# A change to a kernel

A Trainium2 kernel in raw Bass. Each change is traced through the code before it is run; then its result is given, and at the end why.

## The inputs

From the reference program:

~~~python
D_MODEL = 1024
BATCH = 1
SEQ = 512
DEPTH = 2
DA_HEADS = 4
DA_HEAD_DIM = 64
DA_V_DIM = 2 * DA_HEAD_DIM
DA_QK = 2 * DA_HEADS * DA_HEAD_DIM
DA_WIDTH = DA_HEADS * DA_V_DIM
DIL_GROUPS = ((128, 1), (512, 4), (2048, 16))
DB_HEADS = 8
DB_HEAD_DIM = 64
DB_WIDTH = DB_HEADS * DB_HEAD_DIM
N_BRANCH = 2
FFN_HIDDEN = -(-8 * D_MODEL // (3 * 256)) * 256
ROPE_THETA = 10000.0
Q_BLOCK = 128
NORM_EPS = 1e-6
SUBLN_EPS = 1e-5
NEG_INF = -1e30
IN_SIZES = [DA_QK, DA_QK, DA_WIDTH] + [DB_WIDTH] * (3 * len(DIL_GROUPS)) + [N_BRANCH * D_MODEL]
IN_COLS = sum(IN_SIZES)
CHUNK = 64
EPS = 1e-6
NEG_INF_2 = -1e30
N_MIXERS = 4
GROUP_W = D_MODEL // N_MIXERS
D_MIX = N_MIXERS * GROUP_W
HEAD_DIM = 64
POOL_WINDOWS = (2, 4, 8, 16)
N_POOL_GROUPS = len(POOL_WINDOWS)
POOL_GROUP = GROUP_W // N_POOL_GROUPS
CA_HEADS = GROUP_W // HEAD_DIM
CA_LEFT_CHUNKS = 8
CA_MAX_REL = 256
CA_REL_SIZE = CHUNK + CA_MAX_REL
SA_HEADS = GROUP_W // HEAD_DIM
IDX_HEADS = 8
IDX_DIM = 64
MLA_HEADS = 4
def setup_inputs(seed=0):
    out = dict(first_inputs(seed))
    for name, value in second_inputs(seed + 1).items():
        if name != "x":
            out[name + "_2"] = value
    return out
def setup_inputs(seed=0):
    import zlib
    import numpy as np
    out = dict(_drawn_inputs(seed))
    spreads = {}
    factors = {'t5_table_2': 6.379,
     'b_mod_2': 3.206,
     'g_mix_2': 5.669,
     'pool_scale_2': 5.902,
     'ca_rel_2': 6.601,
     'mla_g_cq_2': 8.0,
     'mla_g_ckv_2': 8.0,
     'mla_w_uq_2': 3.475,
     'g_group_2': 5.748,
     'g_ffn_2': 5.739}
    for name, (base, spread) in spreads.items():
        noise = np.random.default_rng([zlib.crc32(name.encode()), seed]).standard_normal(out[name].shape)
        drawn = base * np.exp(spread * noise) if base else spread * noise
        out[name] = jnp.asarray(drawn.astype(out[name].dtype))
    for name, factor in factors.items():
        out[name] = (out[name] * factor).astype(out[name].dtype)
    return out
~~~

## The kernel

This version passes the check below. Parts that the changes do not touch are left out, as marked.

~~~python
import math
from contextlib import ExitStack
import numpy as np
import concourse.bass as bass
from concourse import mybir
F32 = mybir.dt.float32
F32R = mybir.dt.float32r
ACT = mybir.ActivationFunctionType
ALU = mybir.AluOpType
AX = mybir.AxisListType.X
P = 128
DEPTH = 2
SEQ = 512
DM = 1024
KT = DM // P
TT = SEQ // P
FFN = 2816
FT = FFN // P
NEG = -1e30
FILL = -3.0e38
NORM_EPS, SUBLN_EPS = 1e-6, 1e-5
DA_HEADS, DL_PAIRS, DL = 4, 4, 4
# ... lines 23 to 26 left out
HEADS = 4
# ... lines 28 to 30 left out
SPAN = 2 * SEQ
TOEP = SEQ + SEQ - P
PADW = 16
RING = 4
CUTS = 2
MODS = 6 * DM // P
MW = 1536 + P
CH1_DA, CH1_DL, CH1_AB, CH1_WO, CH1_GU, CH1_DN, CH1 = 0, 16, 64, 72, 80, 124, 148
CH2_Z, CH2_WO, CH2_GU, CH2_DN, CH2 = 0, 22, 30, 74, 98
V1_MIXPRE, V1_MIXPOST, V1_FFNPRE, V1_FFNPOST, V1_SUBLN, V1_LINIT, V1_LAM, V1 = 0, 8, 16, 24, 32, 33, 35, 35 + 256
V2_BMOD, V2_GMIX, V2_POOL, V2_GCQ, V2_GCKV, V2_GGRP, V2_GFFN, V2 = 0, 48, 56, 58, 60, 61, 69, 77
class Ring:
    def __init__(self, full, read):
        self.full, self.read, self.n = full, read, len(full)
    def slot(self, u):
        return u % self.n
# ... lines 47 to 54 left out
        return self.read[u % self.n], self.turn(u, i, K) + 2
    def filled(self, u):
# ... lines 57 to 62 stand in the diff
        self.eng, self.sem, self.n, self.loop = eng, sem, 0, None
    def __call__(self, ins):
        self.n += 1
        ins.then_inc(self.sem, 1)
        value = self.n
        if self.loop is not None:
            i, K = self.loop
            value = i * K + self.n
        until(self.eng, self.sem, value)
    def enter(self, i, K):
        self.loop, self.before = (i, K), self.n
    def leave(self, times):
# ... lines 75 to 80 stand in the diff
    ctx = ExitStack()
    with ctx:
        def sb(name, shape, where=ctx, dtype=F32):
            return where.enter_context(nc.sbuf_tensor(name, shape, dtype))
# ... lines 85 to 88 left out
        def sem(name):
            return ctx.enter_context(nc.semaphore(name))
# ... lines 91 to 99 left out
        T_full, T_read = sems("T_full", 2), sems("T_read", 2)
        vec_in = sem("vec_in")
# ... lines 102 to 116 stand in the diff
        nb_full = sem("nb_full")
        p_full = sem("p_full")
# ... lines 119 to 121 left out
        sg_full, mg_full = sem("sg_full"), sem("mg_full")
        tmp_full = sem("tmp_full")
        dve_did, act_did, pool_did = sem("dve_did"), sem("act_did"), sem("pool_did")
        ca_in, tab_in = sem("ca_in"), sem("tab_in")
        z_full, z2_full = sem("z_full"), sem("z2_full")
        relu_used = sem("relu_used")
# ... lines 128 to 135 stand in the diff
        psG = ctx.enter_context(nc.psum_tensor("psG", [P, 2, 512], F32))
        psS = ctx.enter_context(nc.psum_tensor("psS", [P, 2, 1024], F32))
        psT = ctx.enter_context(nc.psum_tensor("psT", [P, 2, 512], F32))
        xT = sb("xT", [P, KT, SEQ])
        at_h = region("h_words", 2 * KT * SEQ, ctx)
        hHi, hLo = at_h("hHi", 0, KT, SEQ, dtype=F32R), at_h("hLo", KT * SEQ, KT, SEQ, dtype=F32R)
# ... lines 142 to 144 left out
        tick = sb("tick", [P, 4])
        ident, ones = sb("ident", [P, P]), sb("ones", [P, P])
        eps = sb("eps", [P, 2])
        sq = sb("sq", [P, 2, SEQ])
        rms, rstd = sb("rms", [P, SEQ]), sb("rstd", [P, SEQ])
        tmp = sb("tmp", [P, 2, SEQ])
        acc, square = sq[:, 0, :], sq[:, 1, :]
        def add_square(dve, did, src):
            did(dve.tensor_tensor(square, src, src, ALU.mult))
            did(dve.tensor_tensor(acc, acc, square, ALU.add))
        e_rows = nc.dram_tensor("e_rows", (1 + DEPTH, HEADS, SPAN), F32, kind="Internal").ap()
# ... lines 156 to 212 stand in the diff
        weights_1, weights_2 = (t["w"][n:n + DEPTH * ch].rearrange("(l c) p k m -> l c p k m", l=DEPTH)
                                for n, ch in ((0, CH1), (DEPTH * CH1, CH2)))
        def next_loads(sp, first, total=None):
# ... lines 216 to 229 left out
        def load_chunk(sp, w, l, c, at=None):
            sp.dma_start(wring[:, c % RING, :, :], w[l, c if at is None else at]).then_inc(w_full[c % RING], 16)
        def next_chunks(sp, w, l, c, times, also=None):
# ... lines 233 to 264 left out
        def gemm(pe, u, c, rhs, kts, i=None, Ku=0, Kc=0, start=True, stop=True, ready=None):
            pe.wait_ge(w_cut[c % CUTS], c // CUTS + 1 if i is None else i * (Kc // CUTS) + (c // CUTS + 1))
            if start:
                pe.wait_ge(*G.is_free(u, i, Ku))
# ... lines 269 to 275 stand in the diff
            mm.then_inc(G.filled(u) if stop else w_used, 1)
        def tiles(a, first=0):
            return lambda j: a[:, first + j, :]
        def high_act(act, n0, src, hi, n, ready, done):
            for j in range(n):
                act.wait_ge(ready, n0 + j + 1)
# ... lines 282 to 289 stand in the diff
                pe.wait_ge(sq_full, q0 + j + 1)
                mm = pe.matmul(psT[:, T.slot(tt), :], ones[:, :], sq[:, (q0 + j) % 2, :], start=(j == 0), stop=(j == n - 1))
                if j < n - 1:
                    mm.then_inc(sq_used, 1)
            mm.then_inc(T.filled(tt), 1)
# ... lines 295 to 297 left out
        def norm_act_squares(act, st, tt, src, n, ready=None):
            for j in range(n):
                if ready is not None:
                    ready(j)
                old = st.n - 2
                if old >= 0:
                    if old in st.ends:
                        act.wait_ge(*T.is_full(st.ends[old]))
                    else:
                        act.wait_ge(sq_used, old + 1 - len([e for e in st.ends if e < old]))
                act.activation(sq[:, st.n % 2, :], src(j), ACT.Square).then_inc(sq_full, 1)
# ... lines 309 to 316 stand in the diff
            act.wait_ge(*T.is_full(tt))
            act.activation(rms[:, :], psT[:, T.slot(tt), :], ACT.Sqrt, bias=eps[:, e:e + 1], scale=1.0 / width).then_inc(rms_full, 1)
        def norm_dve(dve, tt, r):
            dve.wait_ge(rms_full, r + 1)
            dve.reciprocal(rstd[:, :], rms[:, :]).then_inc(T.emptied(tt), 1)
            dve.wait_ge(*T.is_read(tt))
        blk = ExitStack()
        HID = FT * SEQ
        at = region("words1", 2 * HID + 4096, blk)
# ... lines 326 to 332 left out
        PT = at("PT", 17408, 2048)
        oaT, obT = at("oaT", 19456, DA_HEADS, SEQ), at("obT", 21504, DL_PAIRS, SEQ)
# ... lines 335 to 341 stand in the diff
        vT, rot, sl = sq, tmp, tmp
        ropec, ropes = sb("ropec", [P, SEQ], blk), sb("ropes", [P, SEQ], blk)
        vec, bmod = sb("vec", [P, V1], blk), sb("bmod", [P, MODS], blk)
# ... lines 345 to 353 left out
        GK_DA, TK_DA, GK_DL = 6, 6, 16
        g_Q0, g_DA = 0, 3
        d_GATE, d_VT, d_Q, d_K, d_OUT, d_V = range(GK_DA)
        g_DL = g_DA + (DA_HEADS - 1) * GK_DA + 3
        g_AB = g_DL + DL_PAIRS * GK_DL
        g_WO = g_AB + 2 * KT
        g_GU = g_WO + KT
        g_DN = g_GU + 2 * FT
        t_N1 = 0
# ... lines 363 to 386 stand in the diff
                @block.sync
                def _(sp):
                    w = weights_1
                    sp.dma_start(vec[:, :], t["v1"][l]).then_inc(vec_in, 16)
                    for s in w_full:
                        sp.sem_inc(s, 16)
# ... lines 393 to 412 left out
                @block.tensor
# ... lines 414 to 422 stand in the diff
                        def scores(n):
# ... lines 424 to 475 left out
                    with pe.Fori(0, DL_PAIRS) as i:
# ... lines 477 to 524 left out
                        for n in range(UK + 3):
# ... lines 526 to 533 left out
                            if n >= 3:
# ... lines 535 to 557 stand in the diff
                    credits(act, T)
                    act.sem_inc(w_high, CUTS)
# ... lines 560 to 563 left out
                    def rope_turn(slot, ps, n):
                        act.wait_ge(rot_free, n)
                        for a, b in ((0, 1), (1, 0), (2, 3), (3, 2)):
                            ins = act.activation(rot[32 * a:32 * a + 32, slot, :], ps[32 * b:32 * b + 32, :], ACT.Copy,
# ... lines 568 to 693 left out
                    with act.Fori(0, 2) as i:
                        for j in range(4):
                            act.wait_ge(mg_full, i * 4 + j + 1)
                            act.activation(sgs[:, j % 2, 0, :], gates[:, i * 4 + j, :], ACT.Sigmoid)
                            act.activation(sgs[:, j % 2, 1, :], gates[:, i * 4 + (KT + j), :], ACT.Sigmoid).then_inc(sg_full, 1)
                            follow(act, CH1_AB + j, g_AB + 2 * j + 1, i, 4, 8)
# ... lines 700 to 706 stand in the diff
                    act.activation(cb[:, :], cb[:, :], ACT.Silu).then_inc(cb_full, 1)
                    with act.Fori(0, FT // 2) as i:
                        for j in range(2):
                            act.wait_ge(hid_full, i * 2 + j + 1)
                            act.wait_ge(*G.is_full(g_GU + 2 * j, i, 4))
                            act.activation(sl[:, j, :], psG[:, G.slot(g_GU + 2 * j), :], ACT.Silu).then_inc(G.emptied(g_GU + 2 * j), 1)
# ... lines 713 to 716 left out
                    next_high(act, 0)
# ... lines 718 to 732 stand in the diff
                        pool.sem_inc(s, 1)
                    rest_pool(pool, 0, lambda j: tmp[:, j % 2, :], tiles(hHi), tiles(hLo), KT, h_high, h_full)
# ... lines 735 to 745 stand in the diff
                    credits(dve, G)
                    credits(dve, S)
                    dve.sem_inc(rot_free, 2)
                    dve.sem_inc(mg_full, 2)
                    dve.sem_inc(hid_full, 2)
                    dve.wait_ge(vec_in, 16)
                    lam = vec[:, V1_LAM:V1_LAM + 256].rearrange("p (n d) -> p n d", n=4)
                    for j in range(2):
                        did(dve.tensor_tensor(lamj[:, :], lam[:, 2 * j, :], lam[:, 2 * j + 1, :], ALU.mult))
                        ins = dve.reduce_sum(small[:, j:j + 1], lamj[:, :], AX)
                        if j:
                            ins.then_inc(lam_e, 1)
# ... lines 758 to 770 stand in the diff
                    did(dve.tensor_tensor(small[:, 5:6], small[:, 4:5], vec[:, V1_LINIT:V1_LINIT + 1], ALU.subtract))
                    neg_lam, sub_g = small[:, 5:6], small[:, 8:9]
                    def rope_add(slot, ps, emptied, n_rots, o, classes):
                        until(dve, rot_full, n_rots)
                        dve.tensor_tensor(rot[:, slot, :], rot[:, slot, :], ropes[:, :], ALU.mult)
                        ins = dve.scalar_tensor_tensor(ra[:, :], ps, QSCALE[slot], ropec[:, :], ALU.mult, ALU.mult)
# ... lines 777 to 864 left out
                    with dve.Fori(0, 2) as i:
                        did.enter(i, 8)
                        for j in range(4):
                            until(dve, sg_full, i * 4 + j + 1)
                            for b in range(2):
                                u = g_AB + 2 * j + b
                                until(dve, *G.is_full(u, i, 8))
                                dve.tensor_tensor(t2[:, b, :], psG[:, G.slot(u), :], sgs[:, j % 2, b, :], ALU.mult).then_inc(G.emptied(u), 1)
# ... lines 873 to 875 left out
                            did(dve.tensor_tensor(t2[:, 0, :], t2[:, 0, :], t2[:, 1, :], ALU.add))
                            did(dve.tensor_copy(hHi[:, k, :], t2[:, 0, :]))
# ... lines 878 to 886 stand in the diff
                    def branch(g0, tt, r, gain, x0, buf, last=False):
                        did(dve.memset(acc, 0.0))
                        with dve.Fori(0, 2) as i:
                            did.enter(i, 8)
                            for j in range(4):
                                until(dve, *G.is_full(g0 + j, i, 4))
                                dve.tensor_copy(buf[:, i * 4 + j, :], psG[:, G.slot(g0 + j), :]).then_inc(G.emptied(g0 + j), 1)
                                until(dve, *G.is_read(g0 + j, i, 4))
                                add_square(dve, did, buf[:, i * 4 + j, :])
# ... lines 896 to 914 stand in the diff
                        dve.tensor_tensor_reduce(modw[:, j % 2, :], modw[:, j % 2, :], cb[:, :], 1.0, 0.0, ALU.mult, ALU.add,
# ... lines 916 to 934 left out
                        modulate(n)
# ... lines 936 to 942 stand in the diff
            dump(nc, ctx, xT, out)
            return
        blk = ExitStack()
        at = region("words2", 2 * HID + 4608, blk)
# ... lines 947 to 961 left out
        yT = at_h("yT", KT * SEQ, KT, SEQ)
        x_out = at_h("x_out", 0, KT, SEQ)
        gfin, vec2 = sb("gfin", [P, KT], blk), sb("vec2", [P, V2], blk)
        modc, gains = sb("modc", [P, MODS], blk), sb("gains", [P, 2, KT], blk)
# ... lines 966 to 972 left out
        gz = {name: g_Z + n for n, name in enumerate(z_order)}
# ... lines 974 to 977 left out
        g_WO2 = g_O + 6
        g_GU2 = g_WO2 + KT
# ... lines 980 to 982 left out
        idx = [(qt, hp) for qt in range(1, TT) for hp in range(IDX_HEADS // 2)]
        NI = len(idx)
# ... lines 985 to 990 stand in the diff
        with nc.Block() as block:
            @block.sync
            def _(sp):
                for dst, src in ((gfin, "g_final"), (c16, "rope16c"), (s16, "rope16s")):
                    sp.dma_start(dst[:, :], t[src]).then_inc(fin_a, 16)
                sp.dma_start(inv_n[:, :, :], t["inv_n"]).then_inc(fin_a, 16)
                sp.wait_ge(fin_a, 64)
            @block.vector
            def _(dve):
                dve.memset(T_causal[:, :], 0.0).then_inc(fin_c, 1)
                dve.wait_ge(fin_c, 1)
                dve.memset(T_causal[0:CHUNK, SEQ - CHUNK:SEQ], NEG)
        with nc.Fori(0, DEPTH) as l:
            with nc.Block() as block:
# ... lines 1005 to 1013 stand in the diff
                    sp.wait_ge(scr, 32 * DEPTH)
                    sp.dma_start(T_ca[:, :, :], skewed(l + 1)).then_inc(ca_in, 16)
                    sp.wait_ge(d_full, 2)
                    sp.dma_start(T_t5[:, :, :], skewed(0)).then_inc(tab_in, 16)
                    next_chunks(sp, w, l, 6 * RING, CH2 // RING - 6)
                    for c in range(CH2 - CH2 % RING, CH2):
                        sp.wait_ge(w_cut[c % CUTS], (c - RING) // CUTS + 1)
                        load_chunk(sp, w, l, c)
                    next_loads(sp, l * CH2 + (DEPTH * CH1 + CH2), CH2)
                @block.tensor
# ... lines 1024 to 1030 stand in the diff
                        if n == 0:
                            pe.wait_ge(*G.is_read(gz[6]))
                            pe.wait_ge(*G.is_read(gz[5]))
# ... lines 1034 to 1038 left out
                    for name in z_order:
                        if isinstance(name, str):
# ... lines 1041 to 1043 left out
                            pe.wait_ge(*G.is_free(u))
                            for c in range(TT):
# ... lines 1046 to 1052 stand in the diff
                        if 9 <= name < 9 + NI:
                            index_scores(name - 9)
# ... lines 1055 to 1125 left out
                            values(n - 4)
                    for j in range(4):
# ... lines 1128 to 1144 stand in the diff
                    credits(act, T)
# ... lines 1146 to 1152 stand in the diff
                        act.activation(o, psG[:, G.slot(u), :] if s is None else s, ACT.Copy, scale=scale).then_inc(G.emptied(u), 1)
                    act.sem_inc(w_high, CUTS)
# ... lines 1155 to 1285 left out
                def _(dve):
# ... lines 1287 to 1289 left out
                    dve.wait_ge(vec_in, 16)
                    dve.sem_inc(hid_full, 2)
# ... lines 1292 to 1304 stand in the diff
                        if n == 0:
                            dve.wait_ge(*G.is_read(gz["v7"]))
# ... lines 1307 to 1309 left out
                        for b in range(2):
                            r, w = relu[:, n % 2, b, 0:nk], iws[:, qt, 2 * hp + b:2 * hp + b + 1]
                            if hp == 0 and b == 0:
                                ins = dve.tensor_scalar(o, r, w, None, ALU.mult)
                            else:
                                ins = dve.scalar_tensor_tensor(o, r, w, o, ALU.mult, ALU.add)
# ... lines 1316 to 1400 left out
                    for j in range(4):
                        norm_dve(dve, t_GN + j, 3 + j)
# ... lines 1403 to 1408 stand in the diff
                            did.enter(i, 8)
                            for j in range(4):
                                until(dve, *G.is_full(g0 + j, i, 4))
                                xk = xT[:, i * 4 + j, :]
                                dve.scalar_tensor_tensor(xk, psG[:, G.slot(g0 + j), :], modc[:, bass.ds(i * 4 + (col + j), 1)], xk,
                                                         ALU.mult, ALU.add).then_inc(G.emptied(g0 + j), 1)
                                until(dve, *G.is_read(g0 + j, i, 4))
                                add_square(dve, did, xk)
# ... lines 1417 to 1423 stand in the diff
                            g, u = g_GU2 + 2 * j, g_GU2 + 2 * j + 1
                            until(dve, *G.is_read(g, i, 4))
                            until(dve, *G.is_full(u, i, 4))
                            dve.tensor_tensor(tmp[:, j, :], tmp[:, j, :], psG[:, G.slot(u), :], ALU.mult).then_inc(G.emptied(u), 1)
# ... lines 1428 to 1434 left out
        with nc.Block() as block:
            @block.scalar
            def _(act):
                credits(act, T)
# ... lines 1439 to 1445 stand in the diff
                    for a in range(TT):
                        mm = pe.transpose(psG[:, k % 2, a * P:(a + 1) * P], x_out[:, k, a * P:(a + 1) * P], ident[:, :])
                    mm.then_inc(G.filled(k), 1)
            @block.vector
            def _(dve):
                credits(dve, G)
                norm_dve(dve, 0, 0)
                for k in range(KT):
                    dve.scalar_tensor_tensor(x_out[:, k, :], xT[:, k, :], gfin[:, k:k + 1], rstd[:, :], ALU.mult, ALU.mult).then_inc(h_full, 1)
                for k in range(KT):
                    dve.wait_ge(*G.is_full(k))
                    dve.tensor_copy(o_sb[:, :, k * P:(k + 1) * P], psG[:, k % 2, :].rearrange("p (a d) -> p a d", a=TT)).then_inc(G.emptied(k), 1)
            @block.sync
            def _(sp):
                for k in (KT - 2, KT - 1):
                    sp.wait_ge(*G.is_read(k))
                sp.dma_start(out.rearrange("(a p) d -> p a d", p=P), o_sb[:, :, :]).then_inc(out_sem, 16)
                sp.wait_ge(out_sem, 16)
# ... lines 1464 to 1484 left out
    t5_pick = (np.arange(32)[:, None] == bucket[None, :]).astype(f)
    ridx = np.clip(-rel, -(CHUNK - 1), 256) + CHUNK - 1
    ca_pick = np.zeros((3 * P, SPAN), f)
# ... lines 1488 to 1499 left out
    part = w[:, cols] if not isinstance(cols, int) else w[:, cols:cols + P]
# ... lines 1501 to 1512 left out
        def put(part, k0=0):
# ... lines 1514 to 1542 left out
        for at, name in ((V1_MIXPRE, "norm_mix_pre"), (V1_MIXPOST, "norm_mix_post"), (V1_FFNPRE, "norm_ffn_pre"),
                         (V1_FFNPOST, "norm_ffn_post"), (V1_SUBLN, "subln_g")):
# ... lines 1545 to 1550 left out
    v2 = np.zeros((DEPTH, P, V2), f)
# ... lines 1552 to 1560 left out
        tiles = [o["u"], o["u"] + P] + [o["iq"] + P * j for j in range(4)]
# ... lines 1562 to 1576 left out
        for at, v in ((V2_BMOD, a["b_mod_2"]), (V2_GMIX, a["g_mix_2"]), (V2_POOL, a["pool_scale_2"]),
                      (V2_GCQ, a["mla_g_cq_2"]), (V2_GCKV, a["mla_g_ckv_2"]), (V2_GGRP, a["g_group_2"]),
                      (V2_GFFN, a["g_ffn_2"])):
# ... lines 1580 to 1606 left out
~~~

## The check

Each version is built for the chip and then run in the instruction-level simulator with its race detector on. The run must end, and the outputs must be finite and agree with the reference within bounds. A version can fail by a data race, a semaphore race, a deadlock, NaN or inf, wrong values, a read of memory that it has not written, or a refusal by the build. The simulator fills memory that was never written with NaN and refuses most reads of bytes that still belong to an earlier tile.

## Change 1, to the kernel above

~~~diff
--- before.py
+++ after.py
@@ -57,6 +57,7 @@
         return self.full[u % self.n]
     def emptied(self, u):
         return self.read[u % self.n]
+BY_DVE = (2, 5, 7)
 QSCALE = (0.125, 1.0)
 class Chain:
     def __init__(self, eng, sem):
@@ -75,6 +76,15 @@
         assert self.n - self.before == self.loop[1], (self.n - self.before, self.loop[1])
         self.n = self.before + times * self.loop[1]
         self.loop = None
+def shared(pool_sem, dve_sem, before=0):
+    def done(j):
+        by_dve = [k for k in BY_DVE if k <= j]
+        if j in BY_DVE:
+            return dve_sem, before * len(BY_DVE) + len(by_dve)
+        return pool_sem, before * (KT - len(BY_DVE)) + j + 1 - len(by_dve)
+    return done
+def counted(sem, before=0):
+    return lambda j: (sem, before + j + 1)
 def until(eng, sem, value):
     eng.wait_ge(sem, value)
 def program(nc, t, out, stop_after=None, dump=None):
@@ -102,15 +112,14 @@
         aux_in = sem("aux_in")
         sq_full, sq_used = sem("sq_full"), sem("sq_used")
         acc_full = sem("acc_full")
-        xsq_full, xsq_used = sem("xsq_full"), sem("xsq_used")
         rms_full = sem("rms_full")
-        h_high, h_full = sem("h_high"), sem("h_full")
-        o_high, o_rest, ob_rest = sem("o_high"), sem("o_rest"), sem("ob_rest")
+        h_high, h_full, hd_full = sem("h_high"), sem("h_full"), sem("hd_full")
+        o_high, o_rest, ob_rest, od_rest = (sem(n) for n in ("o_high", "o_rest", "ob_rest", "od_rest"))
         osq_full = sem("osq_full")
         hid_full = sem("hid_full")
         mod_in, mod_used = sems("mod_in", 2), sem("mod_used")
         cb_in, cb_full = sem("cb_in"), sem("cb_full")
-        x_full = sem("x_full")
+        x_full, xd_full = sem("x_full"), sem("xd_full")
         rot_full, rot_free = sem("rot_full"), sem("rot_free")
         qk_full = sem("qk_full")
         vT_full, v_full = sem("vT_full"), sem("v_full")
@@ -128,8 +137,8 @@
         d_full = sem("d_full")
         last_layer_sem = d_full
         layer_sems = range(w_full[0].num, last_layer_sem.num + 1)
-        const_in, xin, pro_pe, pro_ev, pro_did, out_sem, scr = (sem(n) for n in (
-            "const_in", "x_in", "pro_pe", "pro_ev", "pro_did", "out_done", "scratch_done"))
+        const_in, rope_in, xin, pro_pe, pro_ev, pro_row, pro_did, pro_sum, out_sem, scr = (sem(n) for n in (
+            "const_in", "rope_in", "x_in", "pro_pe", "pro_ev", "pro_row", "pro_did", "pro_sum", "out_done", "scratch_done"))
         pick_in, rows_out = sem("pick_in"), sem("rows_out")
         fin_a, fin_b, fin_c = sem("fin_a"), sem("fin_b"), sem("fin_c")
         G, S, T = Ring(G_full, G_read), Ring(S_full, S_read), Ring(T_full, T_read)
@@ -156,57 +165,6 @@
         e_copies = nc.dram_tensor("e_copies", (1 + DEPTH, HEADS, P * SPAN), F32, kind="Internal").ap()
         def skewed(n):
             return e_copies[n][:, P - 1:P - 1 + P * (SPAN - 1)].rearrange("h (p c) -> p h c", c=SPAN - 1)[:, :, 0:TOEP]
-        with ExitStack() as pro:
-            xin_sb = sb("xin_sb", [P, TT, DM], pro)
-            t5, t5_pick = sb("t5", [32, HEADS], pro), sb("t5_pick", [32, SPAN], pro)
-            ca_rel, ca_pick = sb("ca_rel", [P, DEPTH, 3, HEADS], pro), sb("ca_pick", [P, 3, SPAN], pro)
-            e_sb = sb("e_sb", [HEADS, 1 + DEPTH, SPAN], pro)
-            with nc.Block() as block:
-                @block.sync
-                def _(sp):
-                    sp.dma_start(ident[:, :], t["ident"]).then_inc(const_in, 16)
-                    sp.dma_start(xin_sb[:, :, :], t["x"].rearrange("(a p) d -> p a d", p=P)).then_inc(xin, 16)
-                    sp.dma_start(t5[:, :], t["t5"]).then_inc(pick_in, 16)
-                    sp.dma_start(t5_pick[:, :], t["t5_pick"]).then_inc(pick_in, 16)
-                    sp.dma_start(ca_rel[:, :, :, :], t["ca_rel"].rearrange("l p k h -> p l k h")).then_inc(pick_in, 16)
-                    sp.dma_start(ca_pick[:, :, :], t["ca_pick"]).then_inc(pick_in, 16)
-                    sp.wait_ge(pro_ev, KT + 2 * (1 + DEPTH))
-                    sp.dma_start(e_rows.rearrange("n h m -> h n m"), e_sb[:, :, :]).then_inc(rows_out, 16)
-                @block.vector
-                def _(dve):
-                    dve.memset(ones[:, :], 1.0)
-                    dve.memset(tick[:, :], 0.0)
-                    did = Chain(dve, pro_did)
-                    did(dve.memset(acc, 0.0))
-                    dve.memset(eps[:, 0:1], NORM_EPS)
-                    dve.memset(eps[:, 1:2], SUBLN_EPS)
-                    for k in range(KT):
-                        dve.wait_ge(pro_pe, k + 1)
-                        dve.tensor_copy(xT[:, k, :], psG[:, k % 2, :]).then_inc(pro_ev, 1)
-                    for k in range(KT):
-                        dve.wait_ge(pro_ev, k + 1)
-                        add_square(dve, did, xT[:, k, :])
-                    for k in range(2 * (1 + DEPTH)):
-                        dve.wait_ge(pro_pe, KT + k + 1)
-                        dve.tensor_copy(e_sb[:, k // 2, 512 * (k % 2):512 * (k % 2) + 512], psG[0:HEADS, k % 2, :]).then_inc(pro_ev, 1)
-                @block.tensor
-                def _(pe):
-                    pe.wait_ge(xin, 16)
-                    pe.wait_ge(const_in, 16)
-                    for k in range(KT):
-                        if k >= 2:
-                            pe.wait_ge(pro_ev, k - 1)
-                        for a in range(TT):
-                            mm = pe.transpose(psG[:, k % 2, a * P:(a + 1) * P], xin_sb[:, a, k * P:(k + 1) * P], ident[:, :])
-                        mm.then_inc(pro_pe, 1)
-                    pe.wait_ge(pick_in, 64)
-                    for k in range(2 * (1 + DEPTH)):
-                        n, m = k // 2, slice(512 * (k % 2), 512 * (k % 2) + 512)
-                        pe.wait_ge(pro_ev, KT + k - 1)
-                        parts = [(t5[:, :], t5_pick[:, m])] if n == 0 else [(ca_rel[:, n - 1, j, :], ca_pick[:, j, m]) for j in range(3)]
-                        for j, (a, b) in enumerate(parts):
-                            mm = pe.matmul(psG[0:HEADS, k % 2, :], a, b, start=(j == 0), stop=(j == len(parts) - 1))
-                        mm.then_inc(pro_pe, 1)
         def credits(eng, ring):
             for s in ring.read:
                 eng.sem_inc(s, 1)
@@ -269,7 +227,7 @@
             hi, lo = rhs
             for j, k in enumerate(kts):
                 if ready is not None:
-                    pe.wait_ge(ready[0], ready[1] + j + 1)
+                    pe.wait_ge(*ready(j))
                 for n, (w, r) in enumerate(((wHi, hi), (wHi, lo), (wLo, hi))):
                     mm = pe.matmul(psG[:, G.slot(u), :], w[:, c % CUTS, k, :], r(j),
                                    start=start and j == 0 and n == 0, stop=stop and j == len(kts) - 1 and n == 2)
@@ -282,8 +240,12 @@
                 act.activation(hi(j), src(j), ACT.Copy).then_inc(done, 1)
         def rest_pool(pool, n0, src, hi, lo, n, ready, done):
             for j in range(n):
+                if n == KT and j in BY_DVE:
+                    continue
                 pool.wait_ge(ready, n0 + j + 1)
                 pool.tensor_tensor(lo(j), src(j), hi(j), ALU.subtract).then_inc(done, 1)
+        def h_done(n):
+            return shared(h_full, hd_full, n)
         def norm_pe(pe, tt, q0, n):
             pe.wait_ge(*T.is_free(tt))
             for j in range(n):
@@ -309,8 +271,7 @@
                 st.n += 1
             st.ends[st.n - 1] = tt
         def norm_pe_sum(pe, tt, n):
-            if n:
-                pe.wait_ge(acc_full, n)
+            pe.wait_ge(acc_full, n)
             pe.wait_ge(*T.is_free(tt))
             pe.matmul(psT[:, T.slot(tt), :], ones[:, :], acc, start=True, stop=True).then_inc(T.filled(tt), 1)
         def norm_act_root(act, tt, width, e):
@@ -335,7 +296,6 @@
         mask = at("mask", 23552, DL, DL_KEYS)
         branch_1 = at("branch_1", 0, KT, SEQ)
         branch_2 = at_h("branch_2", KT * SEQ, KT, SEQ)
-        xsq = at_h("xsq", 0, 2, SEQ)
         sgs, t2 = at("sgs", 8192, 2, 2, SEQ), at("t2", 10240, 2, SEQ)
         oaHi, obHi = at("oaHi", 11264, DA_HEADS, SEQ, dtype=F32R), at("obHi", 13312, DL_PAIRS, SEQ, dtype=F32R)
         oaLo, obLo = at("oaLo", 19456, DA_HEADS, SEQ, dtype=F32R), at("obLo", 21504, DL_PAIRS, SEQ, dtype=F32R)
@@ -363,24 +323,77 @@
         t_DA = 1
         t_DL = t_DA + TK_DA * DA_HEADS
         t_N2 = t_DL + 16 * DL_PAIRS
-        t_N3, t_N4 = t_N2 + 1, t_N2 + 2
+        t_N3, t_N4, t_X = t_N2 + 1, t_N2 + 2, t_N2 + 3
         UK = 8
         s_DL = DA_HEADS * 4
+        xin_sb = at("xin_sb", 0, TT, DM)
+        t5, t5_pick = at("t5", 4096, HEADS), at("t5_pick", 4104, SPAN)
+        ca_rel, ca_pick = at("ca_rel", 5128, DEPTH, 3, HEADS), at("ca_pick", 5152, 3, SPAN)
+        e_sb = at("e_sb", 8224, 1 + DEPTH, SPAN)
         with nc.Block() as block:
             @block.sync
             def _(sp):
-                sp.dma_start(ropec[:, :], t["ropec"]).then_inc(const_in, 16)
-                sp.dma_start(ropes[:, :], t["ropes"]).then_inc(const_in, 16)
-                sp.wait_ge(const_in, 48)
+                sp.dma_start(ident[:, :], t["ident"]).then_inc(const_in, 16)
+                sp.dma_start(xin_sb[:, :, :], t["x"].rearrange("(a p) d -> p a d", p=P)).then_inc(xin, 16)
+                sp.dma_start(t5[0:32, :], t["t5"]).then_inc(pick_in, 16)
+                sp.dma_start(t5_pick[0:32, :], t["t5_pick"]).then_inc(pick_in, 16)
+                sp.dma_start(ca_rel[:, :, :, :], t["ca_rel"].rearrange("l p k h -> p l k h")).then_inc(pick_in, 16)
+                sp.dma_start(ca_pick[:, :, :], t["ca_pick"]).then_inc(pick_in, 16)
+                sp.dma_start(ropec[:, :], t["ropec"]).then_inc(rope_in, 16)
+                sp.dma_start(ropes[:, :], t["ropes"]).then_inc(rope_in, 16)
                 next_loads(sp, 0)
+                sp.wait_ge(rope_in, 32)
+                sp.wait_ge(pro_row, 2 * (1 + DEPTH))
+                sp.dma_start(e_rows.rearrange("n h m -> h n m"), e_sb[0:HEADS, :, :]).then_inc(rows_out, 16)
                 sp.wait_ge(rows_out, 16)
+            @block.vector
+            def _(dve):
+                did = Chain(dve, pro_did)
+                dve.memset(ones[:, :], 1.0)
+                dve.memset(eps[:, 0:1], NORM_EPS)
+                dve.memset(eps[:, 1:2], SUBLN_EPS)
+                dve.memset(tick[:, :], 0.0)
+                did(dve.memset(acc, 0.0))
+                for k in range(KT):
+                    dve.wait_ge(pro_pe, k + 1)
+                    dve.tensor_copy(xT[:, k, :], psG[:, k % 2, :]).then_inc(pro_ev, 1)
+                for k in range(KT):
+                    dve.wait_ge(pro_ev, k + 1)
+                    add_square(dve, did, xT[:, k, :])
             @block.scalar
             def _(act):
+                for k in range(2 * (1 + DEPTH)):
+                    act.wait_ge(pro_pe, KT + k + 1)
+                    act.activation(e_sb[0:HEADS, k // 2, 512 * (k % 2):512 * (k % 2) + 512], psG[0:HEADS, k % 2, :], ACT.Copy).then_inc(pro_row, 1)
                 for j in range(CUTS):
                     next_high(act, j)
             @block.gpsimd
             def _(pool):
                 next_rest(pool)
+            @block.tensor
+            def _(pe):
+                pe.wait_ge(xin, 16)
+                pe.wait_ge(const_in, 16)
+                for k in range(KT):
+                    if k >= 2:
+                        pe.wait_ge(pro_ev, k - 1)
+                    for a in range(TT):
+                        mm = pe.transpose(psG[:, k % 2, a * P:(a + 1) * P], xin_sb[:, a, k * P:(k + 1) * P], ident[:, :])
+                    mm.then_inc(pro_pe, 1)
+                pe.wait_ge(pick_in, 64)
+                for k in range(2 * (1 + DEPTH)):
+                    n, m = k // 2, slice(512 * (k % 2), 512 * (k % 2) + 512)
+                    if k < 2:
+                        pe.wait_ge(pro_ev, KT + k - 1)
+                    else:
+                        pe.wait_ge(pro_row, k - 1)
+                    parts = [(t5[0:32, :], t5_pick[0:32, m])] if n == 0 else [(ca_rel[:, n - 1, j, :], ca_pick[:, j, m]) for j in range(3)]
+                    for j, (a, b) in enumerate(parts):
+                        mm = pe.matmul(psG[0:HEADS, k % 2, :], a, b, start=(j == 0), stop=(j == len(parts) - 1))
+                    mm.then_inc(pro_pe, 1)
+                pe.wait_ge(pro_did, 1 + 2 * KT)
+                pe.matmul(psT[:, 0, :], ones[:, :], acc, start=True, stop=True).then_inc(pro_sum, 1)
+                pe.wait_ge(pro_sum, 1)
         nc.all_engine_barrier(sems_to_clear=layer_sems)
         with nc.Fori(0, DEPTH) as l:
             with nc.Block() as block:
@@ -414,9 +427,9 @@
                 def _(pe):
                     h = tiles(hHi), tiles(hLo)
                     all_k = range(KT)
-                    norm_pe_sum(pe, t_N1, 0)
+                    pe.sem_inc(T.filled(t_N1), 1)
                     for j in range(3):
-                        gemm(pe, g_Q0 + j, CH1_DA + j, h, all_k, ready=None if j else (h_full, 0))
+                        gemm(pe, g_Q0 + j, CH1_DA + j, h, all_k, ready=None if j else h_done(0))
                     def attend(i, last):
                         def project(d, c):
                             gemm(pe, g_DA + d, CH1_DA + c, h, all_k, i, GK_DA, 4)
@@ -535,23 +548,25 @@
                                 values(n - 3)
                     with pe.Fori(0, 2) as i:
                         for j in range(4):
-                            gemm(pe, g_AB + 2 * j, CH1_AB + j, (tiles(oaHi), tiles(oaLo)), range(4), i, 8, 4, ready=None if j else (o_rest, 0))
-                            gemm(pe, g_AB + 2 * j + 1, CH1_AB + j, (tiles(obHi), tiles(obLo)), range(4, 8), i, 8, 4, ready=None if j else (ob_rest, 0))
+                            gemm(pe, g_AB + 2 * j, CH1_AB + j, (tiles(oaHi), tiles(oaLo)), range(4), i, 8, 4, ready=None if j else counted(o_rest))
+                            gemm(pe, g_AB + 2 * j + 1, CH1_AB + j, (tiles(obHi), tiles(obLo)), range(4, 8), i, 8, 4, ready=None if j else counted(ob_rest))
                     with pe.Fori(0, 2) as i:
                         for j in range(4):
-                            gemm(pe, g_WO + j, CH1_WO + j, h, all_k, i, 4, 4, ready=None if j else (mg_full, 2))
+                            gemm(pe, g_WO + j, CH1_WO + j, h, all_k, i, 4, 4, ready=None if j else counted(mg_full, 2))
                     norm_pe_sum(pe, t_N2, 1)
                     norm_pe(pe, t_N3, 0, KT)
                     with pe.Fori(0, FT // 2) as i:
                         for j in range(4):
-                            gemm(pe, g_GU + j, CH1_GU + j, h, all_k, i, 4, 4, ready=None if j else (h_full, KT))
+                            gemm(pe, g_GU + j, CH1_GU + j, h, all_k, i, 4, 4, ready=None if j else h_done(1))
                     with pe.Fori(0, 2) as i:
                         for j in range(4):
                             for part in range(3):
                                 ks = range(8) if part < 2 else range(FT - 16)
                                 gemm(pe, g_DN + j, CH1_DN + 3 * j + part, (tiles(hidHi, 8 * part), tiles(hidLo, 8 * part)), ks, i, 4, 12,
-                                     start=part == 0, stop=part == 2, ready=None if j else (hid_full, 2 + 8 * part))
+                                     start=part == 0, stop=part == 2, ready=None if j else counted(hid_full, 2 + 8 * part))
                     norm_pe_sum(pe, t_N4, 2)
+                    assert T.slot(t_X) == T.slot(t_N1)
+                    norm_pe(pe, t_X, KT, KT)
                 @block.scalar
                 def _(act):
                     st = Squares()
@@ -700,7 +715,7 @@
                     for j in range(KT):
                         follow(act, CH1_WO + j, g_WO + j)
                     norm_act_root(act, t_N2, DM, 0)
-                    norm_act_squares(act, st, t_N3, lambda j: xT[:, j, :], KT, lambda j: act.wait_ge(x_full, j + 1))
+                    norm_act_squares(act, st, t_N3, lambda j: xT[:, j, :], KT, lambda j: act.wait_ge(*shared(x_full, xd_full)(j)))
                     norm_act_root(act, t_N3, DM, 0)
                     high_act(act, 2 * KT, lambda j: tmp[:, j % 2, :], tiles(hHi), KT, tmp_full, h_high)
                     act.wait_ge(cb_in, 16)
@@ -718,15 +733,13 @@
                     act.wait_ge(*G.is_full(g_DN + KT - 1))
                     next_high(act, 1)
                     norm_act_root(act, t_N4, DM, 0)
-                    for j in range(KT):
-                        act.wait_ge(x_full, KT + j + 1)
-                        if j >= 2:
-                            act.wait_ge(xsq_used, j - 1)
-                        act.activation(xsq[:, j % 2, :], xT[:, j, :], ACT.Square).then_inc(xsq_full, 1)
+                    norm_act_squares(act, st, t_X, tiles(xT), KT, lambda j: act.wait_ge(*shared(x_full, xd_full, 1)(j)))
                 @block.gpsimd
                 def _(pool):
-                    def add_branch(n0, x0):
+                    def add_branch(n0):
                         for j in range(KT):
+                            if j in BY_DVE:
+                                continue
                             pool.wait_ge(tmp_full, n0 + j + 1)
                             pool.tensor_tensor(xT[:, j, :], xT[:, j, :], tmp[:, j % 2, :], ALU.add).then_inc(x_full, 1)
                     for s in w_cut:
@@ -735,11 +748,11 @@
                     cut_rests(pool, CUTS, CH1_AB + CUTS)
                     rest_pool(pool, DA_HEADS, tiles(obT), tiles(obHi), tiles(obLo), DL_PAIRS, o_high, ob_rest)
                     cut_rests(pool, CH1_AB + CUTS, CH1_GU + CUTS)
-                    add_branch(KT, 0)
+                    add_branch(KT)
                     rest_pool(pool, KT, lambda j: tmp[:, j % 2, :], tiles(hHi), tiles(hLo), KT, h_high, h_full)
                     cut_rests(pool, CH1_GU + CUTS, CH1)
                     next_rest(pool)
-                    add_branch(3 * KT, KT)
+                    add_branch(3 * KT)
                 @block.vector
                 def _(dve):
                     did = Chain(dve, dve_did)
@@ -758,13 +771,21 @@
                         else:
                             did(ins)
                     did(dve.tensor_tensor(small[:, 8:9], vec[:, V1_SUBLN:V1_SUBLN + 1], vec[:, V1_LINIT + 1:V1_LINIT + 2], ALU.mult))
-                    def normed(tt, r, gain, n0):
+                    def normed(tt, r, gain, n):
                         norm_dve(dve, tt, r)
+                        cut_done = h_done(n)
+                        def rest(j):
+                            dve.wait_ge(h_high, KT * n + j + 1)
+                            dve.tensor_tensor(hLo[:, j, :], tmp[:, j % 2, :], hHi[:, j, :], ALU.subtract).then_inc(hd_full, 1)
                         for j in range(KT):
                             if j >= 2:
-                                dve.wait_ge(h_full, n0 + j - 1)
+                                dve.wait_ge(*cut_done(j - 2))
                             dve.scalar_tensor_tensor(tmp[:, j % 2, :], xT[:, j, :], vec[:, gain + j:gain + j + 1], rstd[:, :],
                                                      ALU.mult, ALU.mult).then_inc(tmp_full, 1)
+                            if j - 1 in BY_DVE:
+                                rest(j - 1)
+                        if KT - 1 in BY_DVE:
+                            rest(KT - 1)
                     normed(t_N1, 0, V1_MIXPRE, 0)
                     dve.wait_ge(lam_e, 2)
                     did(dve.tensor_tensor(small[:, 4:5], small[:, 3:4], small[:, 2:3], ALU.subtract))
@@ -878,9 +899,8 @@
                             dve.tensor_tensor(hLo[:, k, :], t2[:, 0, :], hHi[:, k, :], ALU.subtract).then_inc(mg_full, 1)
                             until(dve, mg_full, i * 4 + j + 3)
                         did.leave(2)
-                    def add_xsq(j):
-                        if j == 0:
-                            did(dve.memset(acc, 0.0))
+                    def branch(g0, tt, r, gain, n, buf):
+                        did(dve.memset(acc, 0.0))
                         dve.wait_ge(xsq_full, j + 1)
                         dve.tensor_tensor(acc, acc, xsq[:, j % 2, :], ALU.add).then_inc(xsq_used, 1)
                         dve.wait_ge(xsq_used, j + 1)
@@ -896,19 +916,18 @@
                             did.leave(2)
                         dve.sem_inc(acc_full, 1)
                         norm_dve(dve, tt, r)
+                        added = shared(x_full, xd_full, n)
                         for j in range(KT):
                             if j >= 2:
-                                dve.wait_ge(x_full, x0 + j - 1)
-                            dve.scalar_tensor_tensor(tmp[:, j % 2, :], buf[:, j, :], vec[:, gain + j:gain + j + 1], rstd[:, :],
-                                                     ALU.mult, ALU.mult).then_inc(tmp_full, 1)
-                            if last and j >= 3:
-                                add_xsq(j - 3)
-                        if last:
-                            for j in range(KT - 3, KT):
-                                add_xsq(j)
+                                dve.wait_ge(*added(j - 2))
+                            t = tmp[:, j % 2, :]
+                            dve.scalar_tensor_tensor(t, buf[:, j, :], vec[:, gain + j:gain + j + 1], rstd[:, :], ALU.mult, ALU.mult).then_inc(tmp_full, 1)
+                            if j in BY_DVE:
+                                dve.wait_ge(tmp_full, KT * (2 * n + 1) + j + 1)
+                                dve.tensor_tensor(xT[:, j, :], xT[:, j, :], t, ALU.add).then_inc(xd_full, 1)
                     branch(g_WO, t_N2, 9, V1_MIXPOST, 0, branch_1)
                     dve.wait_ge(tmp_full, 2 * KT)
-                    normed(t_N3, 10, V1_FFNPRE, KT)
+                    normed(t_N3, 10, V1_FFNPRE, 1)
                     def modulate(j, i=None):
                         until(dve, mod_in[j % 2], 16 * (j // 2 + 1) if i is None else i * 32 + 16 * (j // 2 + 1))
                         did(dve.memset(tick[:, 2:3], 0.0))
@@ -936,7 +955,7 @@
                     dve.wait_ge(mod_used, MODS)
                     did(dve.tensor_copy(mod1[:, 2 * FT:MODS], small[:, 9:13]))
                     did(dve.tensor_tensor(modv[:, l, :], mod1[:, :], bmod[:, :], ALU.add))
-                    branch(g_DN, t_N4, 11, V1_FFNPOST, KT, branch_2, True)
+                    branch(g_DN, t_N4, 11, V1_FFNPOST, 1, branch_2)
             nc.all_engine_barrier(sems_to_clear=layer_sems)
         blk.close()
         if dump:
@@ -985,6 +1004,7 @@
         t_N1, t_CQ, t_CKV, t_ATT = 0, 1, 2, 3
         t_GN = t_ATT + NU
         t_N2 = t_GN + 4
+        t_X = t_N2 + 1
         q_CQ, q_CKV = 0, 2
         q_GN = 3
         y_tile = {"ca": 2, "sa": 4, "ml": 6}
@@ -1005,9 +1025,9 @@
                 @block.sync
                 def _(sp):
                     w = weights_2
+                    sp.dma_start(vec2[:, :], t["v2"][l]).then_inc(vec_in, 16)
                     for s in w_full:
                         sp.sem_inc(s, 16)
-                    sp.dma_start(vec2[:, :], t["v2"][l]).then_inc(vec_in, 16)
                     sp.dma_start(mw[:, :], t["mw"][l]).then_inc(aux_in, 16)
                     next_chunks(sp, w, l, RING, 5)
                     sp.wait_ge(*G.is_full(gz[21]))
@@ -1024,7 +1044,7 @@
                 def _(pe):
                     h = tiles(hHi), tiles(hLo)
                     all_k = range(KT)
-                    norm_pe_sum(pe, t_N1, 0)
+                    pe.sem_inc(T.filled(t_N1), 1)
                     def index_scores(n):
                         qt, hp = idx[n]
                         nk = P * (qt + 1)
@@ -1046,7 +1066,7 @@
                                 mm = pe.transpose(psG[:, G.slot(u), c * P:(c + 1) * P], vT[:, n % 2, c * P:(c + 1) * P], ident[:, :])
                             mm.then_inc(G.filled(u), 1)
                             continue
-                        gemm(pe, gz[name], CH2_Z + name, h, all_k, ready=None if name else (h_full, 0))
+                        gemm(pe, gz[name], CH2_Z + name, h, all_k, ready=None if name else h_done(0))
                         if name == 15:
                             norm_pe(pe, t_CQ, q_CQ, 2)
                             norm_pe(pe, t_CKV, q_CKV, 1)
@@ -1128,17 +1148,19 @@
                         norm_pe(pe, t_GN + j, q_GN + 2 * j, 2)
                     with pe.Fori(0, 2) as i:
                         for j in range(4):
-                            gemm(pe, g_WO2 + j, CH2_WO + j, h, all_k, i, 4, 4, ready=None if j else (o_rest, 0))
+                            gemm(pe, g_WO2 + j, CH2_WO + j, h, all_k, i, 4, 4, ready=None if j else shared(o_rest, od_rest))
                     norm_pe_sum(pe, t_N2, 1)
                     with pe.Fori(0, FT // 2) as i:
                         for j in range(4):
-                            gemm(pe, g_GU2 + j, CH2_GU + j, h, all_k, i, 4, 4, ready=None if j else (h_full, KT))
+                            gemm(pe, g_GU2 + j, CH2_GU + j, h, all_k, i, 4, 4, ready=None if j else h_done(1))
                     with pe.Fori(0, 2) as i:
                         for j in range(4):
                             for part in range(3):
                                 ks = range(8) if part < 2 else range(FT - 16)
                                 gemm(pe, g_DN2 + j, CH2_DN + 3 * j + part, (tiles(hidHi, 8 * part), tiles(hidLo, 8 * part)), ks, i, 4, 12,
-                                     start=part == 0, stop=part == 2, ready=None if j else (hid_full, 2 + 8 * part))
+                                     start=part == 0, stop=part == 2, ready=None if j else counted(hid_full, 2 + 8 * part))
+                    assert T.slot(t_X) == T.slot(t_N1)
+                    norm_pe_sum(pe, t_X, 2)
                 @block.scalar
                 def _(act):
                     st = Squares()
@@ -1146,7 +1168,10 @@
                     def shifted(n0, col):
                         for j in range(KT):
                             act.wait_ge(z_full, n0 + j + 1)
-                            act.activation(hHi[:, j, :], tmp[:, j % 2, :], ACT.Identity, bias=modc[:, col + j:col + j + 1])
+                            ins = act.activation(hHi[:, j, :], tmp[:, j % 2, :], ACT.Identity, bias=modc[:, col + j:col + j + 1])
+                            if j in BY_DVE:
+                                ins.then_inc(h_high, 1)
+                                continue
                             act.activation(tmp[:, j % 2, :], tmp[:, j % 2, :], ACT.Identity, bias=modc[:, col + j:col + j + 1]).then_inc(h_high, 1)
                     def copy(u, o, s=None, scale=1.0):
                         act.wait_ge(*G.is_full(u))
@@ -1292,13 +1317,22 @@
                     did(dve.tensor_copy(modc[:, :], modv[:, l, :]))
                     for j, (sc, g) in enumerate(((KT, V2_GMIX), (4 * KT, V2_GFFN))):
                         did(dve.scalar_tensor_tensor(gains[:, j, :], modc[:, sc:sc + KT], 1.0, vec2[:, g:g + KT], ALU.add, ALU.mult))
-                    def scaled(tt, r, j0):
+                    def scaled(tt, r, n, col):
                         norm_dve(dve, tt, r)
+                        cut_done = h_done(n)
+                        def rest(j):
+                            dve.wait_ge(h_high, KT * n + j + 1)
+                            dve.scalar_tensor_tensor(hLo[:, j, :], tmp[:, j % 2, :], modc[:, col + j:col + j + 1], hHi[:, j, :],
+                                                     ALU.add, ALU.subtract).then_inc(hd_full, 1)
                         for j in range(KT):
                             if j >= 2:
-                                dve.wait_ge(h_full, KT * j0 + j - 1)
-                            dve.scalar_tensor_tensor(tmp[:, j % 2, :], xT[:, j, :], gains[:, j0, j:j + 1], rstd[:, :], ALU.mult, ALU.mult).then_inc(z_full, 1)
-                    scaled(t_N1, 0, 0)
+                                dve.wait_ge(*cut_done(j - 2))
+                            dve.scalar_tensor_tensor(tmp[:, j % 2, :], xT[:, j, :], gains[:, n, j:j + 1], rstd[:, :], ALU.mult, ALU.mult).then_inc(z_full, 1)
+                            if j - 1 in BY_DVE:
+                                rest(j - 1)
+                        if KT - 1 in BY_DVE:
+                            rest(KT - 1)
+                    scaled(t_N1, 0, 0, 0)
                     def index_sum(n):
                         qt, hp = idx[n]
                         nk = P * (qt + 1)
@@ -1403,6 +1437,9 @@
                         for k in (2 * j, 2 * j + 1):
                             dve.scalar_tensor_tensor(yT[:, k, :], yT[:, k, :], vec2[:, V2_GGRP + k:V2_GGRP + k + 1], rstd[:, :], ALU.mult, ALU.mult).then_inc(o_full, 1)
                         dve.wait_ge(o_full, 2 * j + 2)
+                    for k in BY_DVE:
+                        dve.wait_ge(o_high, k + 1)
+                        dve.tensor_tensor(hLo[:, k, :], yT[:, k, :], hHi[:, k, :], ALU.subtract).then_inc(od_rest, 1)
                     def add_branch(g0, col):
                         did(dve.memset(acc, 0.0))
                         with dve.Fori(0, 2) as i:
@@ -1417,7 +1454,7 @@
                             did.leave(2)
                         dve.sem_inc(acc_full, 1)
                     add_branch(g_WO2, 2 * KT)
-                    scaled(t_N2, 7, 1)
+                    scaled(t_N2, 7, 1, 3 * KT)
                     with dve.Fori(0, FT // 2) as i:
                         did.enter(i, 2)
                         for j in range(2):
@@ -1439,7 +1476,7 @@
                 norm_act_root(act, 0, DM, 0)
             @block.tensor
             def _(pe):
-                norm_pe_sum(pe, 0, 0)
+                pe.sem_inc(T.filled(0), 1)
                 for k in range(KT):
                     pe.wait_ge(h_full, k + 1)
                     pe.wait_ge(*G.is_free(k))
~~~

### Trace

1. Hunks, in order.
- Line 57: `BY_DVE = (2, 5, 7)`.
- Line 75: `shared`, `counted`, which return (semaphore, value) pairs.
- Line 102: `xsq_full`, `xsq_used` go; `hd_full`, `od_rest`, `xd_full` come.
- Line 128: `rope_in`, `pro_row`, `pro_sum` come.
- Line 156: the old prologue block goes. Line 363: its work moves into the second block, with staging in `words1`, and `t_X` comes.
- Lines 269, 282: `gemm` takes `ready(j)`; `rest_pool` skips tiles 2, 5, 7 when n is KT; `h_done` comes.
- Line 309: `norm_pe_sum` always waits. Line 335: the `xsq` tile goes.
- Lines 414, 535: tensor side of part one. Line 700: scalar side. Lines 718, 735: gpsimd `add_branch` skips three tiles.
- Line 758: `normed` gains `rest`.
- Line 878: three lines become two, around `add_xsq` and `branch`. Line 896: the body of `branch` uses `n`, `added`, `xd_full`.
- Line 936: the last call. Lines 985 to 1439: part two, with `shifted`, `scaled`, `hLo` cuts on Vector, `od_rest`, `t_X`.

2. Counts of `shared`. With before=0 the pairs are j=0 (pool,1), 1 (pool,2), 2 (dve,1), 3 (pool,3), 4 (pool,4), 5 (dve,2), 6 (pool,5), 7 (dve,3). With before=1 pool starts after 5 and dve after 3. Gpsimd handles tiles 0, 1, 3, 4, 6, five per pass, so the totals agree.

3. Prologue. Does every staging range fit? `e_sb` ends at word 8224+3072=11296, and the region holds 2*11264+4096=26624 words. `xin_sb` 0..4095, `t5` 4096..4103, `t5_pick` 4104..5127, `ca_rel` 5128..5151 and `ca_pick` 5152..8223 are disjoint.
PSUM: row job k=0 writes bank 0 after `pro_ev >= 7`, when tile 6 has been evacuated; k=1 waits for 8; k=2 waits for `pro_row >= 1`; k=5 waits for 4. Each bank is drained before reuse. The sum waits for `pro_did` at 1+2*8=17, which is the memset plus two increments per tile. `xT`, `ident` and `ones` precede their readers: the chain's later increments follow the `ones` memset on Vector.

4. New norm `t_X` in part one. t_N2 = 1+24+64 = 89, so t_X=92, slot 0, and the assert holds with t_N1=0. The scalar squares begin at st.n=8: old=6 waits for `sq_used` 7; st.n=9 has old=7, the end of t_N3, and waits on T. `acc` is slot 0 of `sq`, and `norm_act_root(act, t_N4, DM, 0)` earlier on Scalar waited for the matmul that reads it. That closes the alias.

5. `normed`, first trips. j=0 and 1 write tmp 0 and 1; j=2 waits for `h_full >= 1`; at j=3, after `h_full >= 2`, `rest(2)` waits for `h_high >= 3` and raises `hd_full` to 1; j=4 waits for `hd_full >= 1`, already posted by that subtraction. j=6 waits for `h_full >= 4`, then runs `rest(5)`; j=7 waits for `hd_full >= 2`, then `rest(7)`. No cycle. The `h_high` wait covers the read of `tmp`, because Scalar reads it after `tmp_full`.

6. Hunk 878. Which lines are left after it? It deletes `def add_xsq(j):`, `if j == 0:` and the deep memset, and inserts `def branch(g0, tt, r, gain, n, buf):` and a memset. The next three lines are context and so remain: `dve.wait_ge(xsq_full, j + 1)`, the add of `xsq[:, j % 2, :]`, and `dve.wait_ge(xsq_used, j + 1)`. Line 887 follows and no hunk covers it: `def branch(g0, tt, r, gain, x0, buf, last=False):`. The headers confirm this: -878,9 +899,8 takes the offset from 21 to 20, and 896 maps to 916.

7. Do the stale xsq names break the build? The first `branch` is defined and immediately rebound by the second at the same indentation, before any call. Its body never runs, so the missing `xsq_full` and `xsq` are never looked up.

8. What does the surviving `branch` compute? Its parameters are g0, tt, r, gain, x0, buf, last. Its body now says `added = shared(x_full, xd_full, n)` and `dve.wait_ge(tmp_full, KT * (2 * n + 1) + j + 1)`. `n` is not a parameter; the 0 or 1 that the calls pass lands in `x0`, which is unused. So `n` comes from the enclosing Vector function. That function has a variable of that name by its use in `modulate(n)`. Which loop last bound it before `branch(g_WO, ...)` lies in lines 777 to 864, which are left out. The tensor side walks its units with `for n in range(UK + 3)`.

9. Consequence for a leftover loop index n >= 1. At j=2 Vector waits on added(0) = (`x_full`, 5n+1). By then Vector has produced tmp tiles 0 and 1 only, so `tmp_full` gained two and gpsimd posts `x_full` 1 and 2, its next add being for tile 3. For n=1 the wait needs 6; for n=7 it needs 36. Gpsimd waits at `tmp_full >= KT + 4` for tile 3, which Vector has not made. Scalar waits for `x_full` and `xd_full` to square tile 2. Nobody advances. If instead n had never been bound there, Python would stop the build with a name error. Only n=0 would let the first call through.

10. Second call. `modulate(n)` runs between the two calls; a value left over from it would have to be exactly 1 for the `x_full` and `tmp_full` counts to fit. So even a lucky first call leaves the second unlikely to fit.

11. Remaining places. Part two: `scaled` has the pattern of step 5, and for tiles 2, 5, 7 `shifted` leaves `tmp` unbiased while Vector adds `modc[:, col + j]` before subtracting `hHi`, so the value is the same. The cut with `od_rest` waits for `o_high`, k+1. The dropped `norm_pe_sum(…, 0)` calls are replaced by `pe.sem_inc(T.filled(...), 1)`, and the sum sits in psT slot 0. Nothing there fails earlier.

12. Weighing. The leftover second definition of `branch` reads an `n` it never receives. The likeliest outcome is that a stale loop index asks `x_full` for a count that cannot arrive, so Vector, gpsimd and Scalar are forecast to stall in the first layer at j=2. A build stop from an unbound name is the alternative, depending on lines not printed.

Verdict before the run: it deadlocks (chance of passing: 4 in 100).

### Result

The version deadlocked.

~~~text
DeadlockException: Deadlock detected!
simulate(): machine quiescent with 46 timeline(s) still parked — deadlock:
  core 0 I-1831: parked on SemWait { wait: SyncWait { sync_type: semaphore, id: 125, ant_name: Some("sq_full"), wait_mode: sem_ge_imm, wait_value: Some(3), wait_reg: None }, receive_overhead_ns: 29 }
  core 0 I-2922: parked on SemWait { wait: SyncWait { sync_type: semaphore, id: 144, ant_name: Some("xd_full"), wait_mode: sem_ge_imm, wait_value: Some(1), wait_reg: None }, receive_overhead_ns: 4 }
  core 0 I-3175: parked on SemWait { wait: SyncWait { sync_type: semaphore, id: 157, ant_name: Some("tmp_full"), wait_mode: sem_ge_imm, wait_value: Some(12), wait_reg: None }, receive_overhead_ns: 35 }
[cut]
~~~

## Trying a fix

Steps 6, 8 and 9 found this. `tmp_full` 12 is gpsimd at tile 3, `xd_full` 1 is Scalar before tile 2's square, and `sq_full` 3 is Tensor in `norm_pe`; Vector's own wait is likely in the cut part. The surviving `branch` must receive `n`.

~~~diff
--- before.py
+++ after.py
@@ -902,9 +902,4 @@
                     def branch(g0, tt, r, gain, n, buf):
                         did(dve.memset(acc, 0.0))
-                        dve.wait_ge(xsq_full, j + 1)
-                        dve.tensor_tensor(acc, acc, xsq[:, j % 2, :], ALU.add).then_inc(xsq_used, 1)
-                        dve.wait_ge(xsq_used, j + 1)
-                    def branch(g0, tt, r, gain, x0, buf, last=False):
-                        did(dve.memset(acc, 0.0))
                         with dve.Fori(0, 2) as i:
                             did.enter(i, 8)
~~~

With `n` bound to 0 and then 1, tile 2 waits for `x_full` 1 or 6, and the `tmp_full` waits start from 8 or 24, matching the two earlier passes of eight. The accumulator is still cleared once, and no live code names `xsq`. No semaphore or space is added. The remaining risk is a second fault further on, in the `t_X` norm or in part two, which the run never reached; the printed counts there agree. Chance of passing: 90 in 100.

The patched version passed the check.

The run confirms the deletion: both calls of `branch` got through, and so did the `t_X` norm and part two, which no run tested alone; nothing was run on a chip. The patch cures the fault and gives up no part of the change. The forecast's "matching the two earlier passes of eight" is false: 8 follows one pass, 24 follows three. Vector's own wait does not stand in the printed part of the message; it is inferred from the other three.

## Why change 1 failed

The rule is Python's: the later of two definitions of one name wins, and a name that is neither its parameter nor set in its body is looked up in the enclosing function. Before the change this `branch` was safe because it counted from its own parameter `x0`, which the calls gave as 0 and `KT`.

A chip would be harmed too, though that is not run; the Trainium skill's page on debugging hangs names unsatisfiable semaphore waits as a cause of kernel hangs.

The trace in hindsight. The forecast was right, and steps 6 to 9 decided it.

Step 9 has one false detail: "Scalar waits for `x_full` and `xd_full` to square tile 2". `shared(x_full, xd_full)(2)` is `xd_full` at 1 alone. Step 3 also gives `t5` the words 4096..4103; with `HEADS = 4` it holds 4096..4099, and the ranges stay disjoint.

The leftover value of `n` in steps 8 and 9 rested on left-out lines. The first result settles that doubt in part: `n` was bound and was not 0, but its value stays unknown. Step 10's second call was not reached there; in the patched version it receives 1 as a parameter and passes.

To carry over. When a nested function is rewritten with a changed signature, check that the old `def` line is gone: a surviving later definition wins, and a parameter it lacks may be taken silently from an enclosing loop variable and put into semaphore counts.
